# Retention, recurrence, gated attention, convolution and feed-forward blocks over 256 tokens

A Trainium2 kernel in Tile, and a series of changes to it. Each change is traced through the code, then its result is given.

Weight panels that are not plain are loaded by DMA into the `raw` tiles, cut into units of at most 1024 columns, and split into a rounded high half and a low remainder held in `b8` tiles; `get` hands these units out in the order of `todo`. The Tensor engine multiplies them into PSUM, using the four `mm` slots of `bank` and the four banks of `quad`, and the Scalar and Vector engines evacuate the results. Each `Step` with a norm weight computes the root-mean-square factors of the two token blocks, and its `spread` turns them into `R`, which carries one factor per token on all 128 partitions. `ffn` walks `_ffn_order`, and `mixer` runs the named steps of `ORDER` one after another, covering gated linear attention, windowed softmax attention and a convolution, with the down projections among the last steps. Tile derives every semaphore from the order in which the code reads and writes its tiles.

## The inputs

The reference program's inputs, by name, type and shape:

~~~text
x: float32 [1, 256, 1024]
positions: int32 [1, 256]
norm1_w: float32 [1, 1024]
w_in: float32 [1, 1024, 7168]
merge_gate_b: float32 [1, 2, 1024]
ret_gn_w: float32 [1, 1024]
w_ret_o: float32 [1, 1024, 1024]
lru_conv_w: float32 [1, 4, 1024]
lru_conv_b: float32 [1, 1024]
lru_w_r: float32 [1, 4, 256, 256]
lru_b_r: float32 [1, 4, 256]
lru_w_i: float32 [1, 4, 256, 256]
lru_b_i: float32 [1, 4, 256]
lru_lambda: float32 [1, 1024]
w_lru_o: float32 [1, 1024, 1024]
w_out: float32 [1, 1024, 1024]
norm2_w: float32 [1, 1024]
ffn_w_up: float32 [1, 1024, 6144]
ffn_conv_w: float32 [1, 3, 3072]
ffn_conv_b: float32 [1, 3072]
ffn_w_down: float32 [1, 3072, 1024]
norm_f_w: float32 [1024]
norm_g_2: float32 [2, 6, 1024]
ffn_w_gate_2: float32 [2, 2, 1024, 2816]
ffn_w_up_2: float32 [2, 2, 1024, 2816]
ffn_w_down_2: float32 [2, 2, 2816, 1024]
w_in_2: float32 [2, 1024, 2064]
gla_w_gate2_2: float32 [2, 16, 128]
gla_b_gate_2: float32 [2, 128]
gla_norm_g_2: float32 [2, 4, 64]
conv_w_2: float32 [2, 31, 256]
conv_b_2: float32 [2, 256]
conv_ln_g_2: float32 [2, 256]
conv_ln_b_2: float32 [2, 256]
swa_sinks_2: float32 [2, 8]
w_out_2: float32 [2, 1024, 1024]
~~~

## The kernel

This version passes the check below. Parts that the changes do not touch are left out, as marked.

~~~python
import numpy as np
from contextlib import ExitStack
import concourse.bass as bass
import concourse.tile as tile
from concourse import mybir
from concourse._compat import with_exitstack
F32 = mybir.dt.float32
F32R = mybir.dt.float32r
I32 = mybir.dt.int32
U8 = mybir.dt.uint8
AF = mybir.ActivationFunctionType
ALU = mybir.AluOpType
AX = mybir.AxisListType
PSUM = bass.MemoryType.PSUM
D = 1024
T = 256
KT = 8
NL = 2
FF1 = 24
FF2 = 22
RH = 4
CW = 31
GROUPS = (2, 1)
NJ = sum(GROUPS)
DEFER = 6
TUNITS = ("cg0", "cg1", "ca0", "ca1", "gq", "gk", "sk", "sq0", "sq1", "sq2", "sq3")
DOWN = {"g0": 0, "g1": 1, "s0": 2, "s1": 3, "s2": 4, "s3": 5, "c0": 6, "c1": 7}
MDEFER = 7
ORDER = """
norm0 norm1 toka0 posta0 turn1 tokb0 postv0 cg0 ca0 cg1 p2 spread ca1 cg gq cgt gk p4 toka1 posta1 ca p3 p1
cau gate1 gate1e gate2 qk dec0 dec6 dec5 diag expo6 sq0 sq1 expo0 dec1 p2 ms0 dec3 dec2 dec4 t4 ms1 t8
expo2 ms6 expo4 sk keys p3 qs0 sq2 keyt postb0 t6 ms7 t4 sq3 ms2 qs1 so00 diap mx00 ms3 le0 le1 le2 le3 exp00
so01 pl0 pl1 mx01 t4 pl2 ms4 exp01 so10 pl3 ms5 mx10 ex1 p2 le4 le5 le6 le7 exp10 tokb1 so11 pl4 mx11 dn0
pl5 exp11 scl0 pl6 postv1 pl7 t4 dn1 scl1 wt0 wt1 t8 wc1 wc0 wo0 wo1 p2 gla_a postb1
wt2 gla_s wc2 wz0 p2 wz1 gla_b wo2 wt3 p4 wc3 conv_a t2 t6 gla_m wo3 conv_m wz2 s0 p4 gla_c wz3 conv_b gla_d
p1 s1 s2 s3 conv_c g0 g1 p3 c0 c1 t4
""".split()
ON_DVE = "wt1".split()
MUNITS = [(n, i) for n in ORDER for i in range({"toka0": 4, "tokb0": 2}.get(n, n in TUNITS))]
MWIDTHS = [800 if n == "toka0" else 1024 for n, _ in MUNITS]
LEVELS = (64, 32, 16, 8, 4, 2, 1)
def _col_layout():
    at, out = 0, {}
    def put(name, n):
        nonlocal at
        out[name] = at
        at += n
    for n in ("n0", "n1", "n2", "g02", "g04", "n3", "g12", "g14"):
        put(n, 8)
    put("mb0", 8); put("mb1", 8); put("gnw", 8)
    put("lcw", 32); put("lcb", 8); put("lbr", 8); put("lbi", 8); put("lam", 8)
    put("fcw", 72); put("fcb", 24)
    for l in range(NL):
        put(f"bg{l}", 1); put(f"gng{l}", 2); put(f"cw{l}", 2 * CW); put(f"cb{l}", 2)
        put(f"lng{l}", 2); put(f"lnb{l}", 2)
    return out, at
def _cst_layout():
    at, out = 0, {}
    def put(name, n):
        nonlocal at
        out[name] = at
        at += n
    put("ident", 128); put("invf", 1); put("sgn", 1); put("hpi", 1); put("ones", 1); put("chunk", 256)
    put("hm", 4); put("nsl", 8); put("qsc", 4)
    return out, at
COLS, NCOLS = _col_layout()
CST, NCST = _cst_layout()
def _ffn_order(ff):
    out = [("up", NJ), ("up", NJ + 1)] + [("down", j) for j in range(NJ)]
    for j in range(NJ + 2, ff):
        out += [("up", j), ("down", j - 2)]
    return out + [("down", ff - 2), ("down", ff - 1)]
@with_exitstack
def build(ctx, tc, I, out):
    nc = tc.nc
    V, S, P, TE = nc.vector, nc.scalar, nc.gpsimd, nc.tensor
    cp = ctx.enter_context(tc.tile_pool(name="cp", bufs=1))
    wp = ctx.enter_context(tc.tile_pool(name="wp", bufs=1))
    ap_ = ctx.enter_context(tc.tile_pool(name="ap", bufs=1))
    pm = ctx.enter_context(tc.tile_pool(name="pm", bufs=4, space=PSUM))
    pa = ctx.enter_context(tc.tile_pool(name="pa", bufs=1, space=PSUM))
    ordered = [tc.manual_schedule()]
    ordered[0].__enter__()
    def free():
        ordered.pop().__exit__(None, None, None)
    def fixed():
        ordered.append(tc.manual_schedule())
        ordered[0].__enter__()
    uid = [0]
    def nm(p):
        uid[0] += 1
        return f"{p}{uid[0]}"
    def sb(tag, shape, dt=F32, bufs=1):
        return ap_.tile(list(shape), dt, tag=tag, name=nm(tag), bufs=bufs)
    def s1(shape=(128, T), dt=F32):
        return sb("s1", shape, dt, bufs=7)
    def s2(shape=(128, 2, T), dt=F32):
        return sb("s2", shape, dt, bufs=4)
    def s4(shape=(128, D), dt=F32):
        return sb("s4", shape, dt, bufs=1)
    def big(dt=F32, shape=(128, KT, T)):
        return sb("b8", shape, dt, bufs=18)
    def tiny(w=8):
        return sb("tiny", (128, 8), bufs=24)[:, :w]
    def bank():
        return pm.tile([128, 512], F32, tag="mm", name=nm("mm"))
    quad = pa.tile([128, 4, 512], F32, tag="acc", name="acc")
    turn_of = [0]
    def acc_tile():
        turn_of[0] += 1
        return quad[:, (turn_of[0] - 1) % 4, :]
    panels, todo, ready = [], [], []
    ahead = [6]
    def plan(src, widths, plain=False):
        panels.append((src, widths, plain))
    def load():
        if panels:
            src, widths, plain = panels.pop(0)
            if plain:
                t = big(shape=(128, 2048))
            else:
                t = wp.tile([128, 2048], F32, tag="raw", name=nm("raw"), bufs=4)
# ... lines 123 to 138 left out
    def split():
        if todo:
            t, a, n, end, plain = todo.pop(0)
            u = None if plain else big(F32R, (128, 2, 1024))
            if u is not None:
                S.copy(u[:, 0, :n], t[:, a : a + n])
            started.append((t, a, n, end, u))
        while len(started) > (lag[0] if todo else 0):
            finish_split()
    chores = []
    def pump(n):
        while todo and n and len(ready) + len(started) <= ahead[0] + lag[0]:
            split()
            n -= 1
    def get(more=True):
        if not ready:
            if not started:
                split()
            if not ready:
                finish_split()
        if more:
            pump(2)
        if chores:
            chores.pop(0)()
        return ready.pop(0)
    def flush():
        while chores:
            chores.pop(0)()
    def mm3(ps, parts, start=True, stop=True, late=False):
        todo = [(x, y) for sh, _, mh, ml in parts for x, y in ((sh, mh), (sh, ml))] + [(sl, mh) for _, sl, mh, _ in parts]
        if not late:
# ... lines 170 to 172 left out
    def proj_t(ps, unit, A, late=False):
        wh, wl = unit
        mm3(ps, [(wh[:, k * 128 : k * 128 + 128], wl[:, k * 128 : k * 128 + 128], hi(A, k), lo(A, k)) for k in range(KT)], late=late)
    def proj_two(unit, A):
        (wh, wl), ps = unit, bank()
        for k in range(KT):
            TE.matmul(ps, wh[:, k * 128 : k * 128 + 128], A[k // 4][:, k % 4, :, :].rearrange("p a b -> p (a b)"), start=k == 0, stop=False)
        for k in range(KT):
            TE.matmul(ps[:, T:], wl[:, k * 128 : k * 128 + 128], hi(A, k), start=False, stop=k == KT - 1)
        return ps
    def added(to, ps):
        t = s1()
        S.copy(t, ps[:, T:])
        V.tensor_tensor(to, ps[:, :T], t, ALU.add)
    def proj_tok(ps, us, A, tt, width, per=2):
        ts = slice(tt * 128, tt * 128 + 128)
        mm3(ps[:, :width], [(hi(A, k)[:, ts], lo(A, k)[:, ts],
                             us[k // per][0][:, (k % per) * width : (k % per) * width + width],
                             us[k // per][1][:, (k % per) * width : (k % per) * width + width]) for k in range(KT)])
# ... lines 192 to 203 left out
    def halves2():
        return [big(F32R, (128, 4, 2, T)) for _ in range(2)]
    def hi(p, k):
        return p[k // 4][:, k % 4, 0, :]
    def lo(p, k):
        return p[k // 4][:, k % 4, 1, :]
    def hi2(p, k):
        return p[k // 4][:, k % 4 : k % 4 + 2, 0, :]
    def lo2(p, k):
        return p[k // 4][:, k % 4 : k % 4 + 2, 1, :]
    def hilo(hi, lo, src):
        S.copy(hi, src)
        V.tensor_tensor(lo, src, hi.bitcast(F32), ALU.subtract)
    def hidden():
        h = sb("hh", (128, 2, T), F32R, bufs=6)
        return h[:, 0, :], h[:, 1, :]
    def load_set(f):
        S.activation(tiny(1), ones[:, 0:1], f)
    def pair(ps):
        return ps.rearrange("p (a b) -> p a b", b=T)
    cst = cp.tile([128, NCST], F32, tag="cst", name="cst")
    cols = cp.tile([128, NCOLS], F32, tag="cols", name="cols")
    msk = cp.tile([128, len(LEVELS) - 2, 64], U8, tag="msk", name="msk")
    identr = cp.tile([128, 128], F32R, tag="identr", name="identr")
    nd = cp.tile([128, T], F32R, tag="nd", name="nd")
    ident = cst[:, CST["ident"] : CST["ident"] + 128]
    ones = cst[:, CST["ones"] : CST["ones"] + 1]
    X = [None, None]
    def load_x():
        t = big(shape=(128, 2, D))
        for c in (0, 512):
            nc.sync.dma_start(t[:, :, c : c + 512], I["x"][:, c : c + 512].rearrange("(a p) d -> p a d", p=128))
        X[:] = [t[:, tt, :] for tt in range(2)]
    def row(i):
        b = sb("row", [128, D])
        nc.sync.dma_start(b, I["rows"][i : i + 1, :].to_broadcast([128, D]))
        return b
    def col(name, i=0):
        a = COLS[name] + i
        return cols[:, a : a + 1]
    def rsq(v, w=1, scale=1.0):
        q, t, o = tiny(w), tiny(w), tiny(w)
        def sq(q):
            if w == 1:
                V.scalar_tensor_tensor(t, q, v, q, ALU.mult, ALU.mult)
            else:
                V.tensor_tensor(t, q, q, ALU.mult)
                V.tensor_tensor(t, t, v, ALU.mult)
# ... lines 252 to 260 left out
    def half_sums(src, junk):
        ss = tiny(2)
        for c, cs in enumerate(halves):
            S.activation(junk[:, cs], src[:, cs], AF.Square, accum_out=ss[:, c : c + 1])
        return ss
    def rms(ss, post=1.0, eps=None):
        v = tiny(1)
        V.scalar_tensor_tensor(v, ss[:, 0:1], D * 1e-6 if eps is None else eps, ss[:, 1:2], ALU.add, ALU.add)
        return rsq(v, 1, 32.0 * post), v
    class Step:
# ... lines 271 to 276 left out
        def update(self, acc, tt, between=lambda: None):
            x, h, u = X[tt], acc[tt], s4()
            if self.post is not None:
                ss = tiny(2)
                junk = s2((128, 512))
                for c, cs in enumerate(halves):
# ... lines 283 to 302 left out
        def turn(self, tt, late=False):
# ... lines 304 to 307 left out
            for c in range(2):
                ps = bank()
                for k in range(4):
                    a = (4 * c + k) * 128
                    TE.transpose(ps[:, k * 128 : k * 128 + 128], X[tt][:, a : a + 128], ident)
                pss.append(ps)
            def part(c, low):
# ... lines 315 to 321 left out
            part(0, False)
            part(0, True)
            part(1, False)
            if late:
                return lambda: part(1, True)
            part(1, True)
        def turn_all(self, between):
            self.A = halves2()
            for c in range(4):
                ps = bank()
                for k in range(2):
                    for tt in range(2):
                        a = (2 * c + k) * 128
                        TE.transpose(ps[:, k * T + tt * 128 : k * T + tt * 128 + 128], X[tt][:, a : a + 128], ident)
                for k in range(2):
                    S.activation(hi(self.A, 2 * c + k), ps[:, k * T : k * T + T], AF.Copy, scale=col(self.wn, 2 * c + k))
                for k in range(2):
                    V.scalar_tensor_tensor(lo(self.A, 2 * c + k), ps[:, k * T : k * T + T], col(self.wn, 2 * c + k),
                                           hi(self.A, 2 * c + k).bitcast(F32), ALU.mult, ALU.subtract)
                if c == 1:
                    between()
        def norm(self, tt):
            if self.wn is not None:
                self.r2[tt], v = rms(half_sums(X[tt], s4()))
                self.eps[tt] = sb("eps", (128, 1), bufs=4)
                V.tensor_scalar(self.eps[tt], v, 1e-6, None, ALU.mult)
            if self.wn is not None and tt:
                self.dg = s1((128, 2, 128))
                for i in range(2):
                    V.tensor_scalar(self.dg[:, i, :], ident, self.r2[i], None, ALU.mult)
        def spread(self):
            ps = bank()
            for i in range(2):
                TE.matmul(ps[:, i * 128 : i * 128 + 128], ones.to_broadcast([128, 128]), self.dg[:, i, :], start=True, stop=True)
            self.R = sb("R", (128, T), bufs=3)
            S.copy(self.R, ps[:, :T])
        def R2(self):
            return self.R.unsqueeze(1).to_broadcast([128, 2, T])
    def downs(step, nk, items, defer, keep=2, hook=None):
        acc = [[quad[:, 2 * tt + c, :] for c in range(2)] for tt in range(2)]
        late = []
        for k, (unit, mh, ml) in enumerate(items):
            if k < nk - defer:
                down(acc, unit, k, nk, mh, ml)
            else:
                late.append((unit, k, nk, mh, ml, (1,)))
                if k + 1 == nk and defer > 2:
                    down(acc, *late.pop(0))
                down(acc, unit, k, nk, mh, ml, (0,))
        flush()
        pump(2)
        if hook:
# ... lines 374 to 397 left out
    def plan_all(src):
        for n in range(src.shape[0]):
            plan(src[n], two)
    plan_all(I["w_ro"])
    plan_all(I["ffn1"])
    for l in range(NL):
# ... lines 404 to 410 left out
        DORDER = [n for n in ORDER if n in DOWN]
        for n in range(4):
            plan(I["wout2"][l, n], two, DORDER[2 * n][0] == "s")
        plan_all(I["ffn2"][l, 1])
    n = CST["ones"]
    nc.scalar.dma_start(cst[:, :n], I["cst"][:, :n])
    nc.scalar.dma_start(cols[:, :8], I["cols"][:, :8])
    pos_i = s1(dt=I32)
    nc.scalar.dma_start(pos_i, I["positions"].to_broadcast([128, T]))
    load_x()
    for _ in range(3):
        load()
    t = tiny(1)
    P.memset(t, 0.0)
    S.activation(t, t, AF.Copy)
    mskf = big(shape=(128, len(LEVELS) - 2 + T // 64, 64))
    nc.sync.dma_start(cst[:, n:], I["cst"][:, n:])
    nc.sync.dma_start(cols[:, 8:], I["cols"][:, 8:])
    nc.sync.dma_start(mskf, I["msk"].rearrange("p (a b) -> p a b", b=64))
    ang, nn, nc_ = s1(), s1(), s1()
    P.tensor_copy(ang, pos_i)
    P.tensor_scalar(ang, ang, cst[:, CST["invf"] : CST["invf"] + 1], None, ALU.mult)
    P.tensor_scalar(nn, ang, float(1 / (2 * np.pi)), 12582912.0, ALU.mult, ALU.add)
    P.tensor_scalar(nn, nn, 12582912.0, None, ALU.subtract)
# ... lines 435 to 439 left out
    P.tensor_copy(nd, mskf[:, : T // 64, :].rearrange("p a b -> p (a b)"))
    P.tensor_copy(identr, ident)
    step = Step(None, None, None, "n0")
    lag[0] = 0
# ... lines 444 to 449 left out
    A = step.A
    sinT, cosT = sb("R", (128, T), bufs=3), sb("R", (128, T), bufs=3)
    sp8 = cp.tile([128, 8], F32, tag="sp8", name="sp8")
    nsp8 = cp.tile([128, 8], F32, tag="nsp8", name="nsp8")
    xc, rg, ig = big(), big(), big()
    XS = halves2()
    def lru_gates(n):
        gh, gl = get()
        for g, (dst, b) in enumerate(((rg, "lbr"), (ig, "lbi"))):
# ... lines 459 to 463 left out
            for i in range(2):
                m = 2 * n + i
                S.activation(dst[:, m, :], ps[:, i * T : i * T + T], AF.Sigmoid, bias=col(b, m))
    ahead[0] = 3
    def proj2(A):
        ps = bank()
        for i in range(2):
            proj_t(ps[:, i * T : i * T + T], get(), A)
        return ps
    def angles():
        S.activation(sinT, ang, AF.Sin, scale=cst[:, CST["sgn"] : CST["sgn"] + 1])
        S.activation(nn, ang, AF.Abs)
        S.activation(cosT, nn, AF.Sin, scale=-1.0, bias=cst[:, CST["hpi"] : CST["hpi"] + 1])
    def tables():
        V.tensor_tensor(sinT, sinT, step.R, ALU.mult)
        V.tensor_tensor(cosT, cosT, step.R, ALU.mult)
    def low(n):
        a = slice(2 * n, 2 * n + 2)
        V.tensor_tensor(lo2(XS, 2 * n), xc[:, a, :], hi2(XS, 2 * n).bitcast(F32), ALU.subtract)
# ... lines 483 to 496 left out
        def high():
            S.copy(hi2(XS, 2 * n), xc[:, 2 * n : 2 * n + 2, :])
# ... lines 499 to 519 left out
        def swap(sw=sw, p3=p3):
            S.copy(sw[0:64], p3[64:128])
            S.copy(sw[64:128], p3[0:64])
        def rotate(sw=sw, p3=p3, n=n):
            dst = qk[:, 2 * n : 2 * n + 2, :]
            V.tensor_tensor(dst, p3, cosT.unsqueeze(1).to_broadcast([128, 2, T]), ALU.mult)
            V.tensor_tensor(sw, sw, sinT.unsqueeze(1).to_broadcast([128, 2, T]), ALU.mult)
            V.tensor_tensor(dst, dst, sw, ALU.add)
# ... lines 528 to 559 left out
    AT = big(shape=(128, RH, 512))
# ... lines 561 to 574 left out
    def scan(m):
        V.tensor_tensor(ig[:, m, :], ig[:, m, :], th[:, m, :], ALU.mult)
        V.tensor_tensor_scan(xc[:, m, :], rg[:, m, :], ig[:, m, :], 0.0, ALU.mult, ALU.add)
    def roots(m):
        S.activation(th[:, m : m + 4, :], th[:, m : m + 4, :], AF.Sqrt)
# ... lines 580 to 591 left out
    outs = []
    mv = sb("gmv", [128, 8, 2])
    parts = [(tt, hp) for hp in range(2) for tt in range(2)]
    def ret_out(n):
        tt, hp = parts[n]
        ps = acc_tile()
        for i in range(2):
            h = 2 * hp + i
            o = ps[:, i * 256 : i * 256 + 256]
            TE.matmul(o, AT[:, h, tt * 128 : tt * 128 + 128], v[:, 0, h * 256 : h * 256 + 256], start=True, stop=tt == 0)
            if tt:
                TE.matmul(o, AT[:, h, 256:384], v[:, 1, h * 256 : h * 256 + 256], start=False, stop=True)
        outs.append(ps)
    def ret_stats(n):
        for i in range(2):
            st = sb("gst", [128, 6], bufs=4)
            V.bn_stats(st, outs[n][:, i * 256 : i * 256 + 256])
            V.bn_aggr(mv[:, 2 * n + i, :], st)
# ... lines 610 to 618 left out
    def ret_turn(f):
        ps = bank()
        for i in range(2):
            for tt in range(2):
                TE.transpose(ps[:, i * T + tt * 128 : i * T + tt * 128 + 128], sg[:, tt, (f + i) * 128 : (f + i) * 128 + 128], ident)
        p = [ps[:, i * T : i * T + T] for i in range(2)]
        for i in range(2):
# ... lines 626 to 628 left out
    def y_low(n):
        V.tensor_tensor(lo2(hs_, 2 * n), gys[n], hi2(hs_, 2 * n).bitcast(F32), ALU.subtract)
# ... lines 631 to 634 left out
        def first():
            V.tensor_tensor(gy, pair(ps), step.R2(), ALU.mult)
            S.activation(gy, gy, AF.Gelu_apprx_tanh)
            if n:
                y_low(n - 1)
        def second():
            V.tensor_tensor(gy, gy, xc[:, 2 * n : 2 * n + 2, :], ALU.mult)
            S.copy(hi2(hs_, 2 * n), gy)
        chores.extend([first, second])
    def behind(n):
        if n:
            ret_stats(n - 1)
        ret_out(n)
    gates(sga, "mb0", behind)
    flush()
    ret_stats(3)
    ve = tiny(8)
    V.tensor_scalar(ve, mv[:, :, 1], 1e-6, None, ALU.add)
    rs = rsq(ve, 8)
# ... lines 654 to 665 left out
        def first():
            ps = bank()
            proj_t(ps[:, 0:T], get(), zs)
            ahead_ps.append(ps)
# ... lines 670 to 686 left out
    nxt = Step(None, None, None, "n1")
    ahead[0] = 4
    downs(nxt, 8, merge(), DEFER)
    def ffn(ff, step, nxt, conv):
        A = step.A
# ... lines 692 to 694 left out
        def products(tt):
            out = []
            for g, w in enumerate(GROUPS):
                if tt == 0 and g == 1:
                    pump(2)
                    step.turn(1)
                out.append(proj_w(first[g], A, tt, 256 * w, 4 // w))
            return out
        def proj_w(us, A, tt, width, per):
            ps = bank()
            proj_tok(ps, us, A, tt, width, per)
            return ps
        def post(tt, pss):
            for g, w in enumerate(GROUPS):
                ps, n = pss[g], 128 * w
                if conv:
                    flat[g][tt] = h = s2((128, 512)) if w == 2 else s1()
                    S.activation(h[:, :n], ps[:, :n], AF.Copy, scale=step.r2[tt])
                    S.copy(h[:, n : 2 * n], ps[:, n : 2 * n])
                else:
                    flat[g][tt] = h = s1()
                    S.activation(h[:, :n], ps[:, :n], AF.Silu, scale=step.r2[tt])
                    V.tensor_tensor(h[:, :n], h[:, :n], ps[:, n : 2 * n], ALU.mult)
        ahead[0] = 10
        pss = products(0)
        step.norm(0)
        post(0, pss)
        pump(2)
        step.norm(1)
        pss = products(1)
        pump(2)
        post(1, pss)
        pump(1)
        def taps(j, gr):
            cv, gate = s1(), gr[:, 0, :]
            S.activation(cv, gate, AF.Identity, bias=col("fcb", j), scale=col("fcw", 48 + j))
            for k in (1, 2):
                V.scalar_tensor_tensor(cv[:, k:], gate[:, : T - k], col("fcw", (2 - k) * 24 + j), cv[:, k:], ALU.mult, ALU.add)
            return j, cv, gr[:, 1, :]
        def gelu(items):
            for _, cv, _ in items:
                S.activation(cv, cv, AF.Gelu_apprx_tanh)
        def finish(items):
            for j, h, val in items:
                V.tensor_tensor(h, h, val, ALU.mult)
                hid[j] = hidden()
                hilo(*hid[j], h)
        def turn_first():
            j, done = 0, []
            for g, w in enumerate(GROUPS):
# ... lines 745 to 747 left out
                for i in range(w):
                    if conv:
                        ps = bank()
                        for part in range(2):
                            for tt in range(2):
                                a = part * T + tt * 128
                                TE.transpose(ps[:, a : a + 128], flat[g][tt][:, part * n + i * 128 : part * n + i * 128 + 128], ident)
                        gr = s2()
                        S.copy(gr, pair(ps))
                        done.append(taps(j + i, gr))
                    else:
                        for tt in range(2):
                            a = i * T + tt * 128
                            TE.transpose(ps[:, a : a + 128], flat[g][tt][:, i * 128 : i * 128 + 128], ident)
                for i in range(w):
                    if not conv:
                        hid[j] = hidden()
                        hilo(*hid[j], ps[:, i * T : i * T + T])
                    j += 1
            if conv:
                gelu(done)
                chores.append(lambda: finish(done))
        def items():
            for kind, j in _ffn_order(ff):
                if j == ff - DEFER + 1:
                    ahead[0] = 12
                if kind == "up":
                    gr = s2()
                    ps = proj_two(get(NJ < j < ff - 1), A)
                    u = get(j + 1 < ff)
                    added(gr[:, 0, :], ps)
                    if j > NJ:
                        V.tensor_tensor(gr[:, 0, :], gr[:, 0, :], step.R, ALU.mult)
                    ps = proj_two(u, A)
                    added(gr[:, 1, :], ps)
                    if j == NJ:
                        turn_first()
                        step.spread()
                        V.tensor_tensor(gr[:, 0, :], gr[:, 0, :], step.R, ALU.mult)
                    if conv:
                        t = [taps(j, gr)]
                        chores.append(lambda t=t: gelu(t))
                    else:
                        h = s1()
                        S.activation(h, gr[:, 0, :], AF.Silu)
                        t = [(j, h, gr[:, 1, :])]
                    chores.append(lambda t=t: finish(t))
                    if j + 1 == ff:
                        flush()
                else:
                    u = get(j + 3 < ff)
                    if j not in hid:
                        flush()
                    yield u, *hid.pop(j)
        downs(nxt, ff, items(), DEFER, 1 if nxt.rf is not None else 2)
    def mixer(l, step, nxt):
        A, r2 = step.A, step.r2
        G1, G2 = big(shape=(128, 2048)), big(shape=(128, 2048))
        gq, gk = G1[:, 0:256], G1[:, 256:512]
        rr = G1[:, 512:1024].rearrange("p (a b) -> p a b", b=256)
        gv = G1[:, 1024:1536].rearrange("p (a b) -> p a b", b=256)
        sv = G1[:, 1536:1792].rearrange("p (a b) -> p a b", b=128)
        bb = G1[:, 1792:2048]
        sq_ = G2[:, 0:1024].rearrange("p (a b) -> p a b", b=T)
        kk = G2[:, 1024:1536].rearrange("p (a b) -> p a b", b=T)
        glt = G2[:16, 1536:1792]
        glr = sb("glr", [128, 2, 16])
        w2 = sb("gw2", [16, 128])
        nc.sync.dma_start(w2, I["gw2"][l])
        snk, nsnk = sb("snk", [128, 8]), sb("nsnk", [128, 8])
        nc.sync.dma_start(snk, I["sinks"][l : l + 1, :].to_broadcast([128, 8]))
        ahead[0] = 5
        free()
        c = {}
        steps = {}
        def copy(name, to, x, scale=None):
            if name in ON_DVE:
                if scale is None:
                    V.tensor_copy(to, x)
                else:
                    V.tensor_scalar(to, x, scale, None, ALU.mult)
            elif scale is None:
                S.copy(to, x)
            else:
                S.activation(to, x, AF.Copy, scale=scale)
        def abank():
            return bank() if "down" in c else acc_tile()
        def add(name, f, *args):
            steps[name] = lambda: f(*args)
        def gated(key, n):
            if key not in c:
                c[key] = abank()
            proj_t(c[key][:, n * T : n * T + T], get(False), A)
# ... lines 841 to 845 left out
        def limit(n):
            ahead[0] = n
        for n in range(3, 11):
            add(f"a{n}", limit, n)
        def tok_a(tt):
            if not tt:
                c["us1"] = [get(False) for _ in range(4)]
            c["p1"] = bank()
            proj_tok(c["p1"], c["us1"], A, tt, 400)
        def tok_b(tt):
            if not tt:
                c["us2"] = [get(False) for _ in range(2)]
            c["p2"] = bank()
            proj_tok(c["p2"], c["us2"], A, tt, 256, 4)
        def post_a(tt):
            p1 = c["p1"]
            S.activation(glr[:, tt, :], p1[:, 384:400], AF.Copy, scale=r2[tt])
            if tt:
                ps = bank()
                for i in range(2):
                    TE.transpose(ps[:16, i * 128 : i * 128 + 128], glr[:, i, :], ident)
            if tt:
                S.copy(glt, ps[:16, 0:T])
        def post_v(tt):
            p1 = c["p1"]
            copy(f"posta{tt}", gv[:, tt, :], p1[:, 0:256], r2[tt])
            copy(f"posta{tt}", sv[:, tt, :], p1[:, 256:384], r2[tt])
        def post_b(tt):
            S.activation(rr[:, tt, :], c["p2"][:, 0:256], AF.Silu, scale=r2[tt])
        add("turn1", step.turn, 1)
        add("spread", step.spread)
# ... lines 877 to 881 left out
        def gate1():
            c["au"], c["mu"] = s1(), s1()
            pg = bank()
            TE.matmul(pg[:, 0:T], w2, glt, start=True, stop=True)
            S.activation(c["au"], pg[:, 0:T], AF.Abs, bias=col(f"bg{l}"))
            V.tensor_scalar(c["mu"], pg[:, 0:T], col(f"bg{l}"), 0.0, ALU.add, ALU.min)
        def gate1e():
            S.activation(c["au"], c["au"], AF.Exp, scale=-1.0)
            S.activation(c["au"], c["au"], AF.Ln, bias=1.0)
        def gate2():
            V.tensor_tensor(c["mu"], c["mu"], c["au"], ALU.subtract)
            V.tensor_tensor_scan(bb, cst[:, CST["chunk"] : CST["chunk"] + T], c["mu"], 0.0, ALU.mult, ALU.add)
        add("gate1", gate1)
        add("gate1e", gate1e)
        add("gate2", gate2)
        def cg():
            c["s"], c["up"] = s2(), sb("cu", [128, 2, CW - 1 + T])
            P.memset(c["up"][:, :, : CW - 1], 0.0)
            V.tensor_tensor(c["s"], pair(c["psg"]), step.R2(), ALU.mult)
        def cgt():
            S.activation(c["s"], c["s"], AF.Tanh, scale=0.5)
        def ca():
            up = c["up"]
            uv = up[:, :, CW - 1 :]
            V.scalar_tensor_tensor(uv, pair(c["psc"]), 0.5, step.R2(), ALU.mult, ALU.mult)
# ... lines 907 to 914 left out
        def taps(n):
            for k, i in left[:n]:
                V.scalar_tensor_tensor(c["ct"][i], c["up"][:, i, k : k + T], col(f"cw{l}", 2 * k + i), c["ct"][i], ALU.mult, ALU.add)
            del left[:n]
# ... lines 919 to 934 left out
        def decays_b(levels):
            for i in levels:
                s = LEVELS[i]
                bv = bb.rearrange("p (n t) -> p n t", t=2 * s)
                V.tensor_tensor(c["z"][:, 1 + i, :].rearrange("p (n t) -> p n t", t=2 * s), bv,
                                bv[:, :, s - 1 : s].to_broadcast([128, T // (2 * s), 2 * s]), ALU.subtract)
        def expo(a, n):
            zs = c["z"][:, a : a + n, :]
            S.activation(zs, zs, AF.Abs)
            S.activation(zs, zs, AF.Exp, scale=-1.0 / 16)
# ... lines 945 to 947 left out
        for i in range(4):
            add(f"expo{2 * i}", expo, 2 * i, 2)
        G3 = big(shape=(128, 2048))
        at = G3[:, 0:1024].rearrange("p (h t c) -> p h t c", h=4, c=128)
        hs = lambda h: slice(32 * h, 32 * h + 32)
        def qk():
            ps, c["qk"] = c["psq"], s1()
            V.scalar_tensor_tensor(gq, ps[:, 0:T], float(np.float32(32.0 ** -0.5)), step.R, ALU.mult, ALU.mult)
            V.tensor_tensor(gk, ps[:, T:], step.R, ALU.mult)
        def diagonal():
            V.tensor_tensor(c["qk"], gq, gk, ALU.mult)
            ps, d = bank(), tiny(8)
            for tt in range(2):
                TE.matmul(ps[:, 4 * tt : 4 * tt + 4], c["qk"][:, tt * 128 : tt * 128 + 128], cst[:, CST["hm"] : CST["hm"] + 4], start=True, stop=True)
            S.copy(d, ps[:, 0:8])
            c["d"] = d
        def diagonal_place():
            d = c["d"]
            for a in range(8):
                copy("diag", at[:, a % 4, a // 4, :], ident, d[:, a : a + 1])
# ... lines 968 to 1006 left out
        def keys():
            V.tensor_tensor(kk[:, 0, :], c["psk"][:, 0:T], step.R, ALU.mult)
            V.tensor_scalar(nsnk, snk, -1.0, None, ALU.mult)
        def keys2():
            copy("keys", kk[0:64, 1, :], kk[64:128, 0, :])
            copy("keys", kk[64:128, 1, :], kk[0:64, 0, :])
        def queries(n):
            for m in (2 * n, 2 * n + 1):
                q = cst[:, CST["qsc"] + m : CST["qsc"] + m + 1]
                V.scalar_tensor_tensor(sq_[:, m, :], c[f"ps{n}"][:, m % 2 * T : m % 2 * T + T], q, step.R, ALU.mult, ALU.mult)
        mx, den, es = (sb(n, [128, 2, 8], bufs=1) for n in ("mx", "den", "es"))
        def part(b, h4, h):
            return c[f"sof{b}{h4}"][h % 2][:, (h - h4) // 2 * T : (h - h4) // 2 * T + 128 * (b + 1)]
# ... lines 1020 to 1038 left out
        def expand(b, h4):
            for h in range(h4, h4 + 4):
                S.activation(c["pr"][b][:, h, :], part(b, h4, h), AF.Exp, bias=mx[:, b, h : h + 1], scale=float(2.0 ** -(h + 1)),
                             accum_out=den[:, b, h : h + 1])
        def scale(b):
            V.tensor_tensor(es[:, b, :], snk, mx[:, b, :], ALU.add)
            S.activation(es[:, b, :], es[:, b, :], AF.Exp)
            V.tensor_tensor(den[:, b, :], den[:, b, :], es[:, b, :], ALU.add)
            V.reciprocal(den[:, b, :], den[:, b, :])
        def scale_all(b):
            pr = c["pr"]
            for h in range(8):
                copy(f"scl{b}", pr[b][:, h, :], pr[b][:, h, :], den[:, b, h : h + 1])
# ... lines 1052 to 1061 left out
        def split_place():
            if "MHL" not in c:
                c["MHL"] = big(F32R)
            return c["MHL"][:, 0:4, :], c["MHL"][:, 4:8, :]
        def gla_a():
            c["go"], c["gsq"] = ps, _ = bank(), s2()
            for tt in range(2):
# ... lines 1069 to 1073 left out
        def gla_s():
            S.activation(c["gsq"], pair(c["go"]), AF.Square)
        def gla_b():
            ve = tiny(8)
            V.tensor_reduce(ve, c["gsq"].rearrange("p a (b c) -> p (a b) c", c=64), AX.X, ALU.add)
            V.tensor_scalar(ve, ve, 1.0 / 64, 1e-6, ALU.mult, ALU.add)
            c["gr"] = rsq(ve, 8)
        def gla_m():
            r = c["gr"]
            c["on"] = on = s2((128, 2, 256))
            V.tensor_tensor(on.rearrange("p a (b c) -> p (a b) c", c=64), c["go"].rearrange("p (a b) -> p a b", b=64),
                            r.unsqueeze(2).to_broadcast([128, 8, 64]), ALU.mult)
            V.tensor_tensor(on, on, rr, ALU.mult)
        def gla_c():
            ps, on = bank(), c["on"]
            for f in range(2):
                for tt in range(2):
                    TE.transpose(ps[:, f * T + tt * 128 : f * T + tt * 128 + 128], on[:, tt, f * 128 : f * 128 + 128], ident)
            c["gt"] = ps
        def gla_d():
            MH, ML = split_place()
# ... lines 1095 to 1097 left out
            for f in range(2):
                V.scalar_tensor_tensor(ML[:, f, :], ps[:, f * T : f * T + T], col(f"gng{l}", f), MH[:, f, :].bitcast(F32), ALU.mult, ALU.subtract)
        add("gla_a", gla_a)
        add("gla_b", gla_b)
        add("gla_c", gla_c)
# ... lines 1103 to 1105 left out
        def win_turn(g):
            pr = c["pr"]
            if "pt" not in c:
                c["pt"] = big(shape=(128, 2, 2, 4, 128))
            ps, ps2 = bank(), bank()
            for h2 in range(2):
                h = 2 * g + h2
                TE.transpose(ps[:, h2 * 256 : h2 * 256 + 128], pr[0][:, h, :], ident)
                TE.transpose(ps[:, h2 * 256 + 128 : h2 * 256 + 256], pr[1][:, h, 0:128], ident)
                TE.transpose(ps2[:, h2 * 128 : h2 * 128 + 128], pr[1][:, h, 128:256], ident)
            c[f"wp{g}"] = ps, ps2
        def win_copy(g):
            pt, (ps, ps2) = c["pt"][:, g % 2], c[f"wp{g}"]
            copy(f"wt{g}", pt[:, :, 0:2, :], ps.rearrange("p (a b c) -> p a b c", a=2, c=128))
            S.copy(pt[:, :, 2, :], ps2[:, 0:256].rearrange("p (a b) -> p a b", b=128))
        def win_out(g):
            po, pt = bank(), c["pt"][:, g % 2]
            for h2 in range(2):
                kv = (2 * g + h2) // 4
                o = po[64 * h2 : 64 * h2 + 64, 0:T]
                TE.matmul(o, sv[:, 0, kv * 64 : kv * 64 + 64], pt[:, h2, 0:2, :].rearrange("p a b -> p (a b)"), start=True, stop=False)
                TE.matmul(po[64 * h2 : 64 * h2 + 64, 128:256], sv[:, 1, kv * 64 : kv * 64 + 64], pt[:, h2, 2, :], start=False, stop=True)
            c[f"po{g}"] = po
        def win_place(g):
            copy(f"wo{g}", c["z"][:, g, :], c[f"po{g}"][:, 0:T])
# ... lines 1131 to 1135 left out
        def conv_a():
            taps(99)
            ps, mv, ve = bank(), sb("cmv", [128, 2, 2]), tiny(2)
            for tt in range(2):
                for i in range(2):
                    TE.transpose(ps[:, tt * 256 + i * 128 : tt * 256 + i * 128 + 128], c["ct"][i][:, tt * 128 : tt * 128 + 128], ident)
            for tt in range(2):
                st = sb("cst_", [128, 6], bufs=2)
                V.bn_stats(st, ps[:, tt * 256 : tt * 256 + 256])
                V.bn_aggr(mv[:, tt, :], st)
            V.tensor_scalar(ve, mv[:, :, 1], 1e-5, None, ALU.add)
            c["cn"] = ps, mv, rsq(ve, 2)
        def conv_m():
            ps, mv, r = c["cn"]
            c["yn"] = yn = s2((128, 2, 256))
            for tt in range(2):
                V.tensor_scalar(yn[:, tt, :], ps[:, tt * 256 : tt * 256 + 256], mv[:, tt, 0:1], r[:, tt : tt + 1], ALU.subtract, ALU.mult)
        def conv_b():
            ps, yn = bank(), c["yn"]
            for f in range(2):
                for tt in range(2):
                    TE.transpose(ps[:, f * T + tt * 128 : f * T + tt * 128 + 128], yn[:, tt, f * 128 : f * 128 + 128], ident)
            c["ctp"] = ps
        def conv_c():
            MH, ML = split_place()
# ... lines 1161 to 1171 left out
        def items():
            for name in order:
                if name not in DOWN:
                    steps[name]()
                    continue
                k = DOWN[name]
                u = get()
                if len(u) == 1:
                    yield u, c["z"][:, k - 2, :], None
                else:
                    k = k if k < 2 else k - 4
                    MH, ML = split_place()
                    yield u, MH[:, k, :], ML[:, k, :]
        c["down"] = True
        downs(nxt, 8, items(), MDEFER, hook=fixed)
    ahead[0] = 6
    step, nxt = nxt, Step(None, None, 0, "n2", nxt)
    ffn(FF1, step, nxt, True)
    for l in range(NL):
        step, nxt = nxt, Step(0.5, 1 + 3 * l, None, f"g{l}2", nxt)
# ... lines 1192 to 1197 left out
def _feat(v):
    v = np.asarray(v)
    v = v.reshape(-1, v.shape[-1] // 128, 128)
    return v.transpose(2, 0, 1).reshape(128, -1)
def _kt(w):
    return w.reshape(w.shape[0] // 128, 128, w.shape[1]).transpose(1, 0, 2)
def _tunits(w):
    n = w.shape[1] // 128
    return w.reshape(8, 128, n, 128).transpose(2, 1, 0, 3).reshape(n, 128, 1024)
def _nunits(w, width=None):
    width = width or w.shape[1]
    n, per = w.shape[1] // width, 1024 // width
    return w.reshape(8 // per, per, 128, n, width).transpose(3, 0, 2, 1, 4).reshape(-1, 128, 1024)
def _panels(u, n):
    return u.reshape(u.shape[0] // n, n, 128, u.shape[2]).transpose(0, 2, 1, 3).reshape(-1, 128, n * u.shape[2])
def _ffn_units(gate, up, down):
    ff = gate.shape[1] // 128
    g, u, d = _tunits(gate), _tunits(up), down.reshape(ff, 128, 1024)
    out, a = [], 0
    for w in GROUPS:
        b = a + 128 * w
        out += list(_nunits(np.concatenate([gate[:, a:b], up[:, a:b]], 1)))
        a = b
    for kind, j in _ffn_order(ff):
        out += [g[j], u[j]] if kind == "up" else [d[j]]
    return _panels(np.stack(out), 2)
def _constants():
    p = np.arange(128)
    c = np.zeros((128, NCST), np.float32)
    c[:, CST["ident"] : CST["ident"] + 128] = np.eye(128)
    c[:, CST["hpi"]] = np.pi / 2
    c[:, CST["ones"]] = 1.0
    half = 64
    inv = np.power(np.float32(10000.0), (-np.arange(half, dtype=np.float32) / np.float32(half)).astype(np.float32)).astype(np.float32)
    c[:, CST["invf"]] = inv[p % 64]
    c[:, CST["sgn"]] = np.where(p < 64, -1.0, 1.0)
    c[:, CST["chunk"] : CST["chunk"] + T] = (np.arange(T) % 64 != 0).astype(np.float32)
    dist = p[:, None] - np.arange(256)[None, :] + 128
    nd = np.where((dist >= 0) & (dist < 128), -dist.astype(np.float32), np.float32(-1e30))
    j = np.arange(T)
    i = np.arange(T)
    ok = (j[:, None] // 64) <= (i[None, :] // 64)
    ret = np.zeros((128, RH * 384), np.float32)
    for h in range(RH):
        lg = np.log1p(-(2.0 ** (-5.0 - h)))
        d = np.where(ok, np.exp(lg * np.abs(i[None, :] - j[:, None])), 0.0) * 128.0 ** -0.5
        a = h * 384
        ret[:, a : a + 256] = d[0:128]
        ret[:, a + 256 : a + 384] = d[128:256, 128:256]
    c[:, CST["hm"] : CST["hm"] + 4] = p[:, None] // 32 == np.arange(4)[None, :]
    c[:, CST["nsl"] : CST["nsl"] + 8] = -(2.0 ** -(np.arange(8) + 1.0))
    c[:, CST["qsc"] : CST["qsc"] + 4] = 0.125 * 2.0 ** (2.0 * np.arange(4) + 1 + (p[:, None] >= 64))
    m = []
    for n in LEVELS[2:]:
# ... lines 1252 to 1254 left out
def _lay_out(x, positions, norm1_w, w_in, merge_gate_b, ret_gn_w, w_ret_o, lru_conv_w, lru_conv_b,
# ... lines 1256 to 1269 left out
    a["cols"] = cat(cc, 1)
    a["cst"], a["ret"], a["msk"] = _constants()
    w = w_in[0]
    q, k, v, g, xl, yl, ga, gb = np.split(w, [512, 1024, 2048, 3072, 4096, 5120, 6144], 1)
# ... lines 1274 to 1294 left out
def kernel(**inputs):
# ... lines 1296 to 1300 left out
    ins = {n: nc.dram_tensor(f"in_{n}", t.shape, mybir.dt.from_np(t.dtype), kind="ExternalInput").ap() for n, t in host.items()}
    out = nc.dram_tensor("out_0", (T, D), F32, kind="ExternalOutput").ap()
# ... lines 1303 to 1307 left out
~~~

## The check

Each version is built for the chip and then run in the instruction-level simulator with its race detector on. The run must end, and the outputs must be finite and agree with the reference within bounds. A version can fail by a data race (a PSUM bank conflict among them), a semaphore race, a deadlock, NaN or inf, wrong values, a read of memory that it has not written, or a refusal by the build. The simulator fills memory that was never written with NaN and refuses most reads of bytes that still belong to an earlier tile. Tile gives a tile its slot at its first write; tiles of one tag take their slots in the order in which the code first writes them, while other ready work may be reordered; a deadlock over slots is found when the kernel is built.

## Change 1, to the kernel above

~~~diff
--- before.py
+++ after.py
@@ -227,7 +227,7 @@
     identr = cp.tile([128, 128], F32R, tag="identr", name="identr")
     nd = cp.tile([128, T], F32R, tag="nd", name="nd")
     ident = cst[:, CST["ident"] : CST["ident"] + 128]
-    ones = cst[:, CST["ones"] : CST["ones"] + 1]
+    ones = cst[:, CST["ones"] : CST["ones"] + 128]
     X = [None, None]
     def load_x():
         t = big(shape=(128, 2, D))
@@ -352,7 +352,7 @@
         def spread(self):
             ps = bank()
             for i in range(2):
-                TE.matmul(ps[:, i * 128 : i * 128 + 128], ones.to_broadcast([128, 128]), self.dg[:, i, :], start=True, stop=True)
+                TE.matmul(ps[:, i * 128 : i * 128 + 128], ones, self.dg[:, i, :], start=True, stop=True)
             self.R = sb("R", (128, T), bufs=3)
             S.copy(self.R, ps[:, :T])
         def R2(self):
@@ -770,7 +770,7 @@
         def items():
             for kind, j in _ffn_order(ff):
                 if j == ff - DEFER + 1:
-                    ahead[0] = 12
+                    ahead[0] = 10
                 if kind == "up":
                     gr = s2()
                     ps = proj_two(get(NJ < j < ff - 1), A)
~~~

The change widens the `ones` view of `cst` from 1 to 128 columns, passes it to the matmul in `spread` without `to_broadcast`, and sets the late `ahead[0]` of the `ffn` to 10 instead of 12. Two things are to be checked: whether all 128 columns of `cst` under `ones` hold 1.0, and whether the weight units split under the new `ahead[0]` reach every `get` in order.

`_cst_layout` gives `ident` columns 0 to 127, `invf`, `sgn` and `hpi` columns 128 to 130, `ones` column 131 and `chunk` columns 132 to 387. The widened view covers 131 to 258, so its columns 1 to 127 are the first 127 of `chunk`. `_constants` fills those with `(np.arange(T) % 64 != 0)`, which is 0.0 at indices 0 and 64. Columns 1 and 65 of the view hold zero. The Trainium skill's page "TensorE: Matmul & The Clock Gate" gives a matmul as `lhsT.T @ rhs`, so column m of `ones` produces partition m of `ps`. Partitions 1 and 65 of `self.R` become 0.0 for all 256 tokens.

The limit `ahead[0]` only ends the loop in `pump`. `split` still takes `todo.pop(0)`, and `get` splits for itself when `ready` and `started` are empty. A limit of 10 splits units later and in the same order.

In `ffn`, `V.tensor_tensor(gr[:, 0, :], gr[:, 0, :], step.R, ALU.mult)` then erases two gate features of each block from `NJ` on, and `gk` in `mixer` loses the same rows.

Verdict: it gives wrong values.

Result: the version gave wrong values.

~~~text
output 0 (1, 256, 1024): relative error 3.701e-01 (under 2e-2 is asked for); farthest at (0, 70, 142): 2.1774044036865234 for -1.5143886804580688
~~~

## Change 2, to the kernel above

~~~diff
--- before.py
+++ after.py
@@ -60,7 +60,7 @@
         nonlocal at
         out[name] = at
         at += n
-    put("ident", 128); put("invf", 1); put("sgn", 1); put("hpi", 1); put("ones", 1); put("chunk", 256)
+    put("ident", 128); put("invf", 1); put("sgn", 1); put("hpi", 1); put("ones", 128); put("chunk", 256)
     put("hm", 4); put("nsl", 8); put("qsc", 4)
     return out, at
 COLS, NCOLS = _col_layout()
@@ -99,9 +99,9 @@
     def s4(shape=(128, D), dt=F32):
         return sb("s4", shape, dt, bufs=1)
     def big(dt=F32, shape=(128, KT, T)):
-        return sb("b8", shape, dt, bufs=18)
+        return sb("b8", shape, dt, bufs=16)
     def tiny(w=8):
-        return sb("tiny", (128, 8), bufs=24)[:, :w]
+        return sb("tiny", (128, 8), bufs=26)[:, :w]
     def bank():
         return pm.tile([128, 512], F32, tag="mm", name=nm("mm"))
     quad = pa.tile([128, 4, 512], F32, tag="acc", name="acc")
@@ -227,7 +227,7 @@
     identr = cp.tile([128, 128], F32R, tag="identr", name="identr")
     nd = cp.tile([128, T], F32R, tag="nd", name="nd")
     ident = cst[:, CST["ident"] : CST["ident"] + 128]
-    ones = cst[:, CST["ones"] : CST["ones"] + 1]
+    ones = cst[:, CST["ones"] : CST["ones"] + 128]
     X = [None, None]
     def load_x():
         t = big(shape=(128, 2, D))
@@ -352,7 +352,7 @@
         def spread(self):
             ps = bank()
             for i in range(2):
-                TE.matmul(ps[:, i * 128 : i * 128 + 128], ones.to_broadcast([128, 128]), self.dg[:, i, :], start=True, stop=True)
+                TE.matmul(ps[:, i * 128 : i * 128 + 128], ones, self.dg[:, i, :], start=True, stop=True)
             self.R = sb("R", (128, T), bufs=3)
             S.copy(self.R, ps[:, :T])
         def R2(self):
@@ -715,7 +715,7 @@
                     flat[g][tt] = h = s1()
                     S.activation(h[:, :n], ps[:, :n], AF.Silu, scale=step.r2[tt])
                     V.tensor_tensor(h[:, :n], h[:, :n], ps[:, n : 2 * n], ALU.mult)
-        ahead[0] = 10
+        ahead[0] = 8
         pss = products(0)
         step.norm(0)
         post(0, pss)
@@ -770,7 +770,7 @@
         def items():
             for kind, j in _ffn_order(ff):
                 if j == ff - DEFER + 1:
-                    ahead[0] = 12
+                    ahead[0] = 10
                 if kind == "up":
                     gr = s2()
                     ps = proj_two(get(NJ < j < ff - 1), A)
@@ -816,7 +816,7 @@
         nc.sync.dma_start(w2, I["gw2"][l])
         snk, nsnk = sb("snk", [128, 8]), sb("nsnk", [128, 8])
         nc.sync.dma_start(snk, I["sinks"][l : l + 1, :].to_broadcast([128, 8]))
-        ahead[0] = 5
+        ahead[0] = 3
         free()
         c = {}
         steps = {}
~~~

The change reserves 128 `cst` columns for `ones` and uses them directly in `spread`, cuts `b8` to 16 slots, raises `tiny` to 26, and lowers three `ahead[0]` values by two. Two things are to be checked: whether the live `b8` tiles fit 16 slots in every phase, and whether `_constants` puts 1.0 in every column that the matmul in `spread` reads.

`pump` stops once `len(ready) + len(started)` exceeds `ahead[0] + lag[0]`, and each unit that is not plain holds one `big` tile. The three lowered limits in `ffn` and `mixer` each ask for two tiles fewer, against two slots fewer; before the first `ffn` the limits stand. Slots settle when a first write may start, and a deadlock over them is found when the kernel is built. No number in a tile depends on the count.

In the new layout `ones` spans columns 131 to 258 and `chunk` starts at 259. `_constants` begins with `np.zeros((128, NCST), np.float32)` and keeps `c[:, CST["ones"]] = 1.0`, which writes column 131 alone. Columns 132 to 258 belong to no other name, so they stay 0.0.

`spread` passes all 128 columns as the stationary operand. Column m yields partition m of `ps`, so only partition 0 of `self.R` carries the token factors and partitions 1 to 127 are zero. The multiplications by `step.R` for `gk`, `kk` and the gates from block `NJ` on in `ffn` then erase 127 of every 128 features.

Verdict: it gives wrong values.

Result: the version gave wrong values.

~~~text
output 0 (1, 256, 1024): relative error 1.364e+00 (under 2e-2 is asked for); farthest at (0, 153, 489): -7.8870134353637695 for 4.395073890686035
~~~

## Change 3, to the kernel above

This one passes the check and is taken as given; a later change starts from it.

~~~diff
--- before.py
+++ after.py
@@ -99,9 +99,9 @@
     def s4(shape=(128, D), dt=F32):
         return sb("s4", shape, dt, bufs=1)
     def big(dt=F32, shape=(128, KT, T)):
-        return sb("b8", shape, dt, bufs=18)
+        return sb("b8", shape, dt, bufs=16)
     def tiny(w=8):
-        return sb("tiny", (128, 8), bufs=24)[:, :w]
+        return sb("tiny", (128, 8), bufs=26)[:, :w]
     def bank():
         return pm.tile([128, 512], F32, tag="mm", name=nm("mm"))
     quad = pa.tile([128, 4, 512], F32, tag="acc", name="acc")
@@ -715,7 +715,7 @@
                     flat[g][tt] = h = s1()
                     S.activation(h[:, :n], ps[:, :n], AF.Silu, scale=step.r2[tt])
                     V.tensor_tensor(h[:, :n], h[:, :n], ps[:, n : 2 * n], ALU.mult)
-        ahead[0] = 10
+        ahead[0] = 8
         pss = products(0)
         step.norm(0)
         post(0, pss)
@@ -770,7 +770,7 @@
         def items():
             for kind, j in _ffn_order(ff):
                 if j == ff - DEFER + 1:
-                    ahead[0] = 12
+                    ahead[0] = 10
                 if kind == "up":
                     gr = s2()
                     ps = proj_two(get(NJ < j < ff - 1), A)
@@ -816,7 +816,7 @@
         nc.sync.dma_start(w2, I["gw2"][l])
         snk, nsnk = sb("snk", [128, 8]), sb("nsnk", [128, 8])
         nc.sync.dma_start(snk, I["sinks"][l : l + 1, :].to_broadcast([128, 8]))
-        ahead[0] = 5
+        ahead[0] = 3
         free()
         c = {}
         steps = {}
~~~

## Change 4, on top of change 3

~~~diff
--- before.py
+++ after.py
@@ -60,7 +60,7 @@
         nonlocal at
         out[name] = at
         at += n
-    put("ident", 128); put("invf", 1); put("sgn", 1); put("hpi", 1); put("ones", 1); put("chunk", 256)
+    put("ident", 128); put("invf", 1); put("sgn", 1); put("hpi", 1); put("ones", 128); put("chunk", 256)
     put("hm", 4); put("nsl", 8); put("qsc", 4)
     return out, at
 COLS, NCOLS = _col_layout()
@@ -227,7 +227,7 @@
     identr = cp.tile([128, 128], F32R, tag="identr", name="identr")
     nd = cp.tile([128, T], F32R, tag="nd", name="nd")
     ident = cst[:, CST["ident"] : CST["ident"] + 128]
-    ones = cst[:, CST["ones"] : CST["ones"] + 1]
+    ones = cst[:, CST["ones"] : CST["ones"] + 128]
     X = [None, None]
     def load_x():
         t = big(shape=(128, 2, D))
@@ -352,7 +352,7 @@
         def spread(self):
             ps = bank()
             for i in range(2):
-                TE.matmul(ps[:, i * 128 : i * 128 + 128], ones.to_broadcast([128, 128]), self.dg[:, i, :], start=True, stop=True)
+                TE.matmul(ps[:, i * 128 : i * 128 + 128], ones, self.dg[:, i, :], start=True, stop=True)
             self.R = sb("R", (128, T), bufs=3)
             S.copy(self.R, ps[:, :T])
         def R2(self):
@@ -1226,7 +1226,7 @@
     c = np.zeros((128, NCST), np.float32)
     c[:, CST["ident"] : CST["ident"] + 128] = np.eye(128)
     c[:, CST["hpi"]] = np.pi / 2
-    c[:, CST["ones"]] = 1.0
+    c[:, CST["ones"] : CST["ones"] + 128] = 1.0
     half = 64
     inv = np.power(np.float32(10000.0), (-np.arange(half, dtype=np.float32) / np.float32(half)).astype(np.float32)).astype(np.float32)
     c[:, CST["invf"]] = inv[p % 64]
~~~

The change reserves 128 columns for `ones` in `cst`, fills them with 1.0 in `_constants`, and passes them to the matmul in `spread` without `to_broadcast`. Two things are to be checked: whether the 128 columns that `spread` reads are loaded and all hold 1.0, and whether the constants after `ones`, from `chunk` to `qsc`, keep matching offsets on host and chip with the wider `cst` fitting SBUF.

`_cst_layout` now places `ones` at columns 131 to 258, and `_constants` sets `c[:, CST["ones"] : CST["ones"] + 128] = 1.0`, the same 128 columns. With `n = CST["ones"]` equal to 131, `nc.sync.dma_start(cst[:, n:], I["cst"][:, n:])` loads all of them, and Tile makes the matmul wait for that write. Each slice of `self.dg` is `ident` scaled per partition by `self.r2[i]`, a diagonal. A full block of ones sums each of its columns, so every partition of `ps` receives the factor of its token. `load_set` reads `ones[:, 0:1]`, still 1.0.

`chunk` moves to 259 to 514, `hm` to 515 to 518, `nsl` to 519 to 526 and `qsc` to 527 to 530. Host fills and chip slices both index through `CST`, and `c` has `NCST` columns, now 531 instead of 404.

The 127 new columns cost 508 bytes per partition. The kernel above fits with 18 `b8` slots of 8192 bytes; the version it starts from holds 16, which leaves 16384 bytes less only two small `tiny` slots. The wider `cst` fits.

Verdict: it passes the check.

Result: the version passed the check.

## Change 5, on top of change 4

~~~diff
--- before.py
+++ after.py
@@ -31,7 +31,7 @@
 cau gate1 gate1e gate2 qk dec0 dec6 dec5 diag expo6 sq0 sq1 expo0 dec1 p2 ms0 dec3 dec2 dec4 t4 ms1 t8
 expo2 ms6 expo4 sk keys p3 qs0 sq2 keyt postb0 t6 ms7 t4 sq3 ms2 qs1 so00 diap mx00 ms3 le0 le1 le2 le3 exp00
 so01 pl0 pl1 mx01 t4 pl2 ms4 exp01 so10 pl3 ms5 mx10 ex1 p2 le4 le5 le6 le7 exp10 tokb1 so11 pl4 mx11 dn0
-pl5 exp11 scl0 pl6 postv1 pl7 t4 dn1 scl1 wt0 wt1 t8 wc1 wc0 wo0 wo1 p2 gla_a postb1
+pl5 exp11 scl0 pl6 postv1 pl7 t4 dn1 wt0 scl1 wt1 t8 wc1 wc0 wo0 wo1 p2 gla_a postb1
 wt2 gla_s wc2 wz0 p2 wz1 gla_b wo2 wt3 p4 wc3 conv_a t2 t6 gla_m wo3 conv_m wz2 s0 p4 gla_c wz3 conv_b gla_d
 p1 s1 s2 s3 conv_c g0 g1 p3 c0 c1 t4
 """.split()
~~~

The change moves the step `wt0` in `ORDER` from after `scl1` to before it. Two things are to be checked: whether the two `bank()` tiles that `win_turn` takes for `wt0` obtain and keep `mm` slots at the earlier position, and whether the `pr[1]` values that `win_turn` transposes for `wt0` already carry the scaling by `den` that `scale_all` applies.

`win_turn` takes `ps, ps2 = bank(), bank()`, two of the four `mm` slots. `scale_all`, the step it now precedes, only copies `pr[b]` onto itself in SBUF and calls no `bank()`. The sequence of `bank()` calls is that of the version it starts from, and `win_copy` still empties both banks at `wc0`. The slots are obtained and kept.

`expand` writes plain exponentials into `c["pr"][1]`, and `scale` leaves the reciprocal of their sum plus the sink term in `den`. Only `scale_all(1)` applies it, in place: `copy(f"scl{b}", pr[b][:, h, :], pr[b][:, h, :], den[:, b, h : h + 1])`. For `g` equal to 0, `win_turn` transposes heads 0 and 1 of `pr[1]`, columns 0 to 255. These reads are now traced before the scaling writes, so Tile makes the copies wait for the transposes, which see unscaled exponentials.

`win_copy`, `win_out` and `win_place` apply no `den`. Columns 128 to 255 of `c["z"][:, 0, :]`, the second token block of heads 0 and 1, carry attention sums that were never normalised.

Verdict: it gives wrong values.

Result: the version gave wrong values.

~~~text
output 0 (1, 256, 1024): relative error 3.288e-01 (under 2e-2 is asked for); farthest at (0, 211, 1022): 1.3336237668991089 for -3.5025582313537598
~~~
